# A change to a kernel

A Trainium2 kernel in raw Bass. Each change is traced through the code before it is run; then its result is given, and at the end why.

## The inputs

From the reference program:

~~~python
D_MODEL = 1024
BATCH = 1
SEQ = 256
DEPTH = 2
CHUNK = 64
D_MIX = D_MODEL
D_LRU = D_MIX // 2
LRU_BLOCKS = 8
LRU_BLOCK = D_LRU // LRU_BLOCKS
CONV_WIDTH = 4
LRU_C = 8.0
D_ATTN = D_MIX - D_LRU
HEAD_DIM = 64
N_Q_HEADS = D_ATTN // HEAD_DIM
N_KV_HEADS = 2
Q_PER_KV = N_Q_HEADS // N_KV_HEADS
D_KV = N_KV_HEADS * HEAD_DIM
WINDOW = 128
WINDOW_CHUNKS = WINDOW // CHUNK
BAND = WINDOW_CHUNKS * CHUNK
ROT_DIM = HEAD_DIM // 4
ROPE_THETA = 500000.0
MASK_VALUE = -1e30
OFF_GATE = D_LRU
OFF_Q = 2 * D_LRU
OFF_K = OFF_Q + D_ATTN
OFF_V = OFF_K + D_KV
D_IN = OFF_V + D_KV
D_FF = 2816
N_EXPERTS = 8
TOP_K = 2
D_FF_EXPERT = 2816
MOE_BLOCK = 256
N_DENSE = (DEPTH + 1) // 2
N_MOE = DEPTH // 2
DEEPNORM_ALPHA = (2 * DEPTH) ** 0.25
DEEPNORM_BETA = (8 * DEPTH) ** -0.25
LN_EPS = 1e-5
kernel_name = 'hybrid_rglru_swa_moe_deepnorm'
F32 = jnp.float32
~~~

The reference program's inputs, by name, type and shape:

~~~text
x: float32 [1, 256, 1024]
ln1_g: float32 [2, 1024]
ln1_b: float32 [2, 1024]
w_in: float32 [2, 1024, 1792]
conv_w: float32 [2, 4, 512]
conv_b: float32 [2, 512]
lru_wa: float32 [2, 8, 64, 64]
lru_ba: float32 [2, 512]
lru_wx: float32 [2, 8, 64, 64]
lru_bx: float32 [2, 512]
lru_lambda: float32 [2, 512]
attn_sink: float32 [2, 8]
w_out: float32 [2, 1024, 1024]
ln2_g: float32 [2, 1024]
ln2_b: float32 [2, 1024]
ffn_w_gate: float32 [1, 1024, 2816]
ffn_w_up: float32 [1, 1024, 2816]
ffn_w_down: float32 [1, 2816, 1024]
router_w: float32 [1, 1024, 8]
router_b: float32 [1, 8]
exp_w_gate: float32 [1, 8, 1024, 2816]
exp_w_up: float32 [1, 8, 1024, 2816]
exp_w_down: float32 [1, 8, 2816, 1024]
~~~

## The kernel

This version passes the check below. Parts that the changes do not touch are left out, as marked.

~~~python
from contextlib import ExitStack
import numpy as np
import concourse.bass as bass
from concourse import mybir
F32 = mybir.dt.float32
F32R = mybir.dt.float32r
I32 = mybir.dt.int32
U32 = mybir.dt.uint32
ALU = mybir.AluOpType
ACT = mybir.ActivationFunctionType
AX = mybir.AxisListType.X
P = 128
T = 256
NT = T // P
D = 1024
KT = D // P
DEPTH = 2
DLRU = 512
CT = DLRU // P
TAPS = 4
HD = 64
NH = 8
NKV = 2
CH = 64
ROT = 16
F = 2816
FC = 256
NCH = F // FC
NE = 8
ALPHA = float((2 * DEPTH) ** 0.25)
# ... lines 31 to 38 left out
SPLIT = 3
HW = PW // 2
MIXP = 11
FFP = 3 * NCH
STREAM = 2 * MIXP + FFP
# ... lines 44 to 48 left out
STEP = {kc: i for i, kc in enumerate(FFORDER)}
# ... lines 50 to 52 left out
T_MID = STEP[("D", NCH - 2)]
# ... lines 54 to 65 left out
NJ = len(CLASSES)
# ... lines 67 to 94 left out
class Steps:
    def __init__(self, eng, sem):
        self.eng, self.sem, self.base, self.k = eng, sem, 0, 0
    def link(self, ins):
        self.mark(ins)
        self.settle()
    def mark(self, ins):
        self.k += 1
        ins.then_inc(self.sem, 1)
    def settle(self):
        self.eng.wait_ge(self.sem, self.base + self.k)
def build(nc, W, x_d, par_d, wbd_d, gb_d, cst_d, rt_d, out_d):
    with ExitStack() as ctx:
# ... lines 108 to 118 left out
        with nc.sbuf_tensor("ah", [P, KT * T], F32R) as ah:
# ... lines 120 to 126 left out
        ident = sb("ident", [P, P])
        par = sb("par", [P, DEPTH, PARW])
        cs = sb("cs", [P, NT, 2, ROT])
        nsp = sb("nsp", [P, 5, DEPTH, CT])
# ... lines 131 to 137 left out
        junk = sb("junk", [P, 11])
# ... lines 139 to 142 left out
        S = sb("S", [P, NT, P])
# ... lines 144 to 156 left out
        xTh = ah[:, :].rearrange("p (k t) -> p k t", k=KT)
# ... lines 158 to 164 left out
        avec = region(0, 1024, pat="p (c t) -> p c t", c=CT)
        up = region(1024, 1040, pat="p (c t) -> p c t", c=CT)
        tmp = region(1024, 1024, pat="p (c t) -> p c t", c=CT)
        uc = region(2064, 1024, pat="p (c t) -> p c t", c=CT)
        ri = region(3088, 2048, pat="p (g c t) -> p g c t", g=2, c=CT)
# ... lines 170 to 175 left out
        qT = region(8208, 1024, pat="p (r t) -> p r t", r=4)
        ropa = region(8208, 320, pat="p (t h n) -> p t h n", t=NT, h=10)
        ropb = region(8528, 320, pat="p (t h n) -> p t h n", t=NT, h=10)
        kT = region(9232, 640, pat="p (g t) -> p g t", g=NKV)
        vo = region(9872, 256, pat="p (t n) -> p t n", t=NT)
        ve = region(10128, 256, pat="p (t n) -> p t n", t=NT)
# ... lines 182 to 219 left out
        bank = ctx.enter_context(nc.psum_tensor("bank", [P, 8, 512], F32))
# ... lines 221 to 228 left out
        def low_of(p):
            return low_slot(place(p)[0])
# ... lines 231 to 235 left out
        used = sem("piece_used")
# ... lines 237 to 259 left out
        at_rdy = sem("at_rdy")
        v_rdy = sem("v_rdy")
        sq_rdy = sem("sq_rdy")
        ylru_rdy = sem("ylru_rdy")
        yh_rdy = sem("yh_rdy")
        yl_rdy = sem("yl_rdy")
        s_ps = sem("s_ps")
# ... lines 267 to 282 left out
        pt_sb = sem("pt_sb")
        pt2_sb = sem("pt2_sb")
# ... lines 285 to 328 left out
        SB = (0, 1, 7, 6)
# ... lines 330 to 333 left out
        def _(sp):
# ... lines 335 to 341 left out
            with sp.Fori(1, rounds) as r:
                for s in range(RING):
                    sp.wait_ge(used, r * (2 * RING) + 2 * (s + 1 - RING))
                    sp.dma_start(raw[s][:, :], W[bass.ds(r * RING + s, 1)].rearrange("a p n -> (a p) n")
                                 ).then_inc(raw_in[s], 16)
            for m in range(NJ * FFP):
                s = SEQ[m % SLOTS]
                if FREE <= m < RAW:
                    sp.wait_ge(used, 2 * (STREAM + m - RAW + 1))
# ... lines 351 to 354 left out
                elif m >= SLOTS:
                    kind, n, i = piece_of(m - SLOTS)
                    if kind == "W":
                        sp.wait_ge(used, 2 * (STREAM + n * FFP + i + 1))
# ... lines 359 to 364 left out
                if i == 0:
                    if J == 1:
                        sp.wait_ge(order_rdy, 1)
                    base = sp.value_load(jobs_i[0:1, J:J + 1], min_val=0, max_val=(NE - 1) * FFP)
# ... lines 369 to 372 left out
            with sp.If(extra > 0):
                with sp.Fori(0, extra) as x_:
                    base = sp.value_load(jobs_i[0:1, bass.ds(x_ + NJ, 1)], min_val=0, max_val=(NE - 1) * FFP)
# ... lines 376 to 389 left out
        def _(pool):
# ... lines 391 to 399 left out
            def job_tables():
# ... lines 401 to 463 left out
                def by_token(dst, values):
# ... lines 465 to 468 left out
                    return G.tensor_tensor(dst.unsqueeze(3), prod2[:, :, :, 0:1], prod2[:, :, :, 1:2], ALU.add)
# ... lines 470 to 475 left out
            for l in range(DEPTH):
# ... lines 477 to 479 left out
                if l == DEPTH - 1:
                    pool.wait_ge(ylru_rdy, 2 * DEPTH)
# ... lines 482 to 500 left out
        def _(pe):
# ... lines 502 to 506 left out
            def transpose_x(ph, t, groups=(0, 1)):
                for g in groups:
# ... lines 509 to 513 left out
                    for k in range(4):
                        last = nc.tensor.transpose(bank[:, xbank(t, g), k * P:(k + 1) * P],
                                                   x[:, t, (4 * g + k) * P:(4 * g + k + 1) * P], ident[:])
# ... lines 517 to 527 left out
            def mixer(l):
                p0 = l * (MIXP + FFP)
                def wslot(p):
                    s = p % SPLIT
                    return (whi[:, s, :].rearrange("p (k n) -> p k n", k=KT),
                            low_of(p).rearrange("p (k n) -> p k n", k=KT))
                def channels(p, b):
                    piece(p)
                    wh, wl = wslot(p)
                    for c in range(2):
                        for k in range(KT):
                            last = three(bank[:, b, c * T:(c + 1) * T], wh[:, k, c * P:(c + 1) * P],
                                         wl[:, k, c * P:(c + 1) * P], xTh[:, k, :], xTl[:, k, :], k == 0, k == KT - 1)
                            if c and k % 4 == 3:
                                last.then_inc(used, 1)
                def rows(p, b, t, first=False, ks=range(KT)):
                    wh, wl = wslot(p)
                    for k in ks:
# ... lines 546 to 549 left out
                        last = three(bank[:, b, t * 256:(t + 1) * 256], xTh[:, k, t * P:(t + 1) * P],
                                     xTl[:, k, t * P:(t + 1) * P], wh[:, k, :], wl[:, k, :], k == 0, k == KT - 1)
                        if t == NT - 1 and k % 4 == 3:
                            last.then_inc(used, 1)
                def gates(cp):
                    pe.wait_ge(wbd_in, 16 * (l + 1))
                    pe.wait_ge(uc_rdy, CT * l + 2 * cp + 2)
# ... lines 557 to 585 left out
                def heads(j):
                    return lambda t, k: (xTh[:, 2 * j + k, t * P:(t + 1) * P], xTl[:, 2 * j + k, t * P:(t + 1) * P])
# ... lines 588 to 592 left out
                pe.wait_ge(rope_rdy, l + 1)
                for b in range(2):
                    for r in range(2):
                        for t in range(NT):
                            last = nc.tensor.transpose(bank[:, 3 + b, r * T + t * P:r * T + (t + 1) * P],
                                                       qkv[:, t, (2 * b + r) * P:(2 * b + r + 1) * P], ident[:])
                    last.then_inc(qT_ps, 1)
                for g in range(NKV):
                    for t in range(NT):
                        last = nc.tensor.transpose(bank[:, 2, g * T + t * P:g * T + (t + 1) * P],
                                                   kd[:, t, g, :], ident[:])
                last.then_inc(qT_ps, 1)
# ... lines 605 to 638 stand in the diff
                    for r in range(4):
                        last = nc.tensor.transpose(bank[:, SB[b], r * P:(r + 1) * P], pr[:, b, r, :], ident[:])
                    last.then_inc(pt_ps, 1)
                pe.wait_ge(yl_rdy, 4 * l + 2)
                second(0, 0)
                second(0, 1)
# ... lines 645 to 665 stand in the diff
                        pe.wait_ge(yl_rdy, 4 * l + j + 1)
                        down(p0 + 7 + j, heads(j), False, j == 3, t)
            def down(p, act_t, first, last_piece, t):
                for k in range(2):
                    piece(p, k)
                    last = downmm(p % SPLIT, low_of(p), k, act_t(t, k), first and k == 0, last_piece and k == 1, t)
                    if t == NT - 1:
# ... lines 673 to 689 stand in the diff
            def gate_up(slot, wlow, half, k, th, tl, t, b):
                wh = whi[:, slot, k * 512:(k + 1) * 512]
                wl = wlow[:, k * 512:(k + 1) * 512]
                kk = 4 * half + k
                return three(bank[:, b, :], th[:, kk, t * P:(t + 1) * P], tl[:, kk, t * P:(t + 1) * P],
                             wh, wl, kk == 0, kk == KT - 1)
            def transpose_h(src, nt):
                for t in range(nt):
                    for k in range(2):
                        last = nc.tensor.transpose(bank[:, 6 + t, k * P:(k + 1) * P], src(t, k), ident[:])
                last.then_inc(hT_ps, 1)
            def dense():
                def gate_up_tile(i, half, t):
                    for k in range(4):
                        if k % 2 == 0:
                            piece(MIXP + i, k // 2)
                        last = gate_up((MIXP + i) % SPLIT, low_of(MIXP + i), half, k, xTh, xTl, t, t)
# ... lines 707 to 713 left out
                        if t == NT - 1 and k % 2:
                            last.then_inc(used, 1)
# ... lines 716 to 721 left out
                for t in range(NT):
                    if t == 0:
                        transpose_x(1, t)
                    for half in range(2):
                        split_ready(1, t, half)
                        gate_up_tile(half, half, t)
                for i, (kind, c) in enumerate(FFORDER[:T_MID]):
                    if i < 2:
                        continue
                    for t in range(NT):
                        if kind == "D":
# ... lines 733 to 737 left out
                            down(MIXP + i, lambda t, k: (hh[:, t, k * P:(k + 1) * P], hl[:, t, k * P:(k + 1) * P]),
# ... lines 739 to 748 left out
                def half(p, k, c, t):
                    piece(p, k)
                    last = downmm(p % SPLIT, low_of(p), k, part(c)(t, k), False, c == NCH - 1 and k == 1, t)
                    if t == NT - 1:
                        last.then_inc(used, 1)
                def turn_last(t):
                    pe.wait_ge(h_rdy, NT * (NCH - 1) + t + 1)
                    for k in range(2):
                        last = nc.tensor.transpose(bank[:, 6 + t, k * P:(k + 1) * P], hs[:, t, k * P:(k + 1) * P],
                                                   ident[:])
                    last.then_inc(hT_ps if t else hT0_ps, 1)
                p = MIXP + T_MID
                pe.wait_ge(hTl_rdy, NCH - 1)
                turn_last(0)
                half(p, 0, NCH - 2, 0)
                turn_last(1)
                half(p, 1, NCH - 2, 0)
                pe.wait_ge(hTl0_rdy, 1)
                down(p + 1, part(NCH - 1), False, True, 0)
                half(p, 0, NCH - 2, 1)
                half(p, 1, NCH - 2, 1)
# ... lines 770 to 785 left out
            def turn_rows(J):
                pe.wait_ge(xr_sb, J)
                for j in range(4):
                    last = nc.tensor.transpose(bank[:, 5, j * P:(j + 1) * P], xr[:, j * P:(j + 1) * P], ident[:])
# ... lines 790 to 794 left out
            def scatter_narrow(t):
                for n in range(2):
                    r = slice(n * NARROW, (n + 1) * NARROW)
                    nc.tensor.matmul(bank[:, 4 + n, :], ST[r, t, :], yh[r, 0:512], start=True, stop=False,
                                     skip_group_check=True)
                for n in range(2):
                    r = slice(n * NARROW, (n + 1) * NARROW)
                    nc.tensor.matmul(bank[:, 4 + n, :], ST[r, t, :], yl[r, 0:512], start=False, stop=True,
                                     skip_group_check=True).then_inc(sc_ps, 1)
            def narrow_piece(kind, c, slot, h):
                w = piece_slot(slot)
# ... lines 806 to 855 left out
            def wide_job(J, n, first):
# ... lines 857 to 859 left out
                for i, (kind, c) in enumerate(FFORDER):
                    slot = (STREAM + n * FFP + i) % SPLIT
                    wl = low_slot(home(J, i)[0])
                    for h in range(2):
# ... lines 864 to 879 left out
                        last.then_inc(used, 1)
# ... lines 881 to 885 left out
            def narrow_job(J, n, wide_before, wide_after):
# ... lines 887 to 891 left out
                def turn_h(c):
                    pe.wait_ge(h_rdy, J * NCH + (NT * NCH + c + 1))
                    for n in range(2):
                        last = nc.tensor.matmul(bank[n * NARROW:(n + 1) * NARROW, 6, 0:P],
                                                he[:, n * NARROW:(n + 1) * NARROW], ident[:], start=True, stop=True)
                    last.then_inc(hT_ps, 1)
                for i, (kind, c) in enumerate(FFORDER):
                    slot, there = home(J, i)
                    pe.wait_ge(raw_in[slot], there)
                    for h in range(2):
# ... lines 902 to 907 left out
                        last = narrow_piece(kind, c, slot, h)
                        if h:
                            last.then_inc(freed, 1)
                        if i == T_MID and h == 0:
# ... lines 912 to 957 left out
            def spread(jobs):
                pe.wait_ge(st_sb, jobs)
                pe.wait_ge(y_tail, 1)
                for t in range(NT):
                    for n in range(2):
                        r = slice(n * NARROW, (n + 1) * NARROW)
# ... lines 964 to 972 left out
        def _(act):
            act.dma_start(ident[:], cst_d[:, 0:P]).then_inc(ident_in, 16)
            def hi_half(p, h):
                if p == 0 and h == 0:
                    act.wait_ge(first_half, 16)
                elif h == 0 or p == 0:
                    act.wait_ge(raw_in[place(p)[0]], place(p)[1])
                if p >= SPLIT:
                    act.wait_ge(used, 2 * (p - SPLIT) + h + 1)
                nc.scalar.activation(whi[:, p % SPLIT, h * HW:(h + 1) * HW], piece_slot(place(p)[0])[:, h * HW:(h + 1) * HW],
                                     ACT.Copy).then_inc(hi_rdy, 1)
            def hi(p):
                for h in range(2):
                    hi_half(p, h)
            def split_x(ph, t):
                for g in range(2):
                    act.wait_ge(xT_ps, 4 * ph + 2 * t + g + 1)
                    nc.scalar.activation(xTh[:, 4 * g:4 * g + 4, t * P:(t + 1) * P],
                                         bank[:, xbank(t, g), :].rearrange("p (k t) -> p k t", k=4),
                                         ACT.Copy).then_inc(xTh_rdy, 1)
            def std(ph, then_hi):
                for t in range(NT):
                    act.wait_ge(var_rdy, NT * ph + t + 1)
                    if ph == 0:
                        act.wait_ge(eps_rdy, 1)
                    nc.scalar.activation(rstd[:, t:t + 1], mv[:, t, 1:2], ACT.Sqrt, bias=eps[:, 0:1]).then_inc(std_rdy, 1)
                    if t == 0 and then_hi:
                        hi_half(then_hi, 1)
                    if ph < 2:
                        split_x(ph + 1, t)
                    if ph == 2:
                        for g in range(2 - t):
                            act.wait_ge(xT_ps, 12 + 2 * t + g + 1)
                            nc.scalar.activation(xT[:, 4 * g:4 * g + 4, t * P:(t + 1) * P],
                                                 bank[:, xbank(t, g), :].rearrange("p (k t) -> p k t", k=4),
                                                 ACT.Copy).then_inc(xTa_rdy, 1)
            def mixer(l):
                p0 = l * (MIXP + FFP)
                if l == 0:
                    split_x(0, 0)
                    hi_half(0, 0)
                    hi_half(0, 1)
# ... lines 1015 to 1017 left out
                    nc.scalar.activation(nsp[:, 2], nsp[:, 1], ACT.Exp, scale=-1.0).then_inc(nsp_e, 1)
                hi(p0 + 2)
                def rows_out(j, b, o):
                    act.wait_ge(used, 2 * (p0 + j + 1))
                    nc.scalar.activation(qkv[:, :, o * 256:(o + 1) * 256],
                                         bank[:, b, :].rearrange("p (t n) -> p t n", t=NT),
                                         ACT.Copy).then_inc(qkv_sb, 1)
                    hi(p0 + j + 3)
                def sigmoids(cp):
                    for g in range(2):
                        b = cp if g == 0 else 7 - cp
                        act.wait_ge(gate_ps, 4 * l + 2 * cp + g + 1)
                        for c in range(2):
                            o = TAPS * CT + (1 + g) * CT + 2 * cp + c
                            last = nc.scalar.activation(ri[:, g, 2 * cp + c, :], bank[:, b, c * T:(c + 1) * T],
                                                        ACT.Sigmoid, bias=par[:, l, o:o + 1])
                        last.then_inc(sig_rdy, 1)
                rows_out(0, 2, 0)
                rows_out(1, 3, 1)
                for j in range(2):
                    act.wait_ge(used, 2 * (p0 + j + 3))
                    nc.scalar.activation(up[:, 2 * j:2 * j + 2, TAPS:TAPS + T],
                                         bank[:, j, :].rearrange("p (c t) -> p c t", c=2), ACT.Copy).then_inc(u_sb, 1)
                    hi(p0 + 5 + j)
                sigmoids(0)
                rows_out(4, 4, 2)
# ... lines 1044 to 1060 stand in the diff
                                         ACT.Copy).then_inc(qT_sb, 1)
# ... lines 1062 to 1076 stand in the diff
                    act.wait_ge(s_max, 5 * l + b + 1)
                    for r in range(4):
                        n = 4 * b + r
                        last = nc.scalar.activation(pr[:, b, r, :], bank[:, SB[b], r * P:(r + 1) * P], ACT.Exp,
                                                    bias=sm[:, 1, n:n + 1], scale=0.125, accum_out=sm[:, 2, n:n + 1])
                    last.then_inc(s_exp, 1)
                    if b == 2:
                        act.wait_ge(s_max, 5 * l + 5)
                        nc.scalar.activation(sm[:, 3, :], sm[:, 3, :], ACT.Exp).then_inc(es_rdy, 1)
                hi(p0 + 9)
                for b in range(2):
                    act.wait_ge(pt_ps, 4 * l + b + 1)
                    nc.scalar.activation(pt[:, b], bank[:, SB[b], :].rearrange("p (r q) -> p r q", r=4),
                                         ACT.Copy).then_inc(pt_sb, 1)
                for g in range(2):
                    act.wait_ge(o_ps, 2 * l + g + 1)
                    nc.scalar.activation(xTh[:, 4 + 2 * g:6 + 2 * g, :],
                                         bank[:, g, :].rearrange("p (r t) -> p r t", r=2), ACT.Copy).then_inc(yh_rdy, 1)
                    hi_half(p0 + 10, g)
                hi(p0 + 11)
                nc.scalar.activation(junk[:, 2 * l:2 * l + 1], ident[:, 0:1], ACT.Sqrt)
                hi_half(p0 + 12, 0)
                std(2 * l, p0 + 12)
            def dense():
                def high_h(c):
                    act.wait_ge(hT_ps, c + 1)
                    nc.scalar.activation(hbuf[c % 2][0], bank[:, 6:8, 0:FC], ACT.Copy).then_inc(hTh_rdy, 1)
                def high_last(t):
# ... lines 1105 to 1108 left out
                    nc.scalar.activation(hbuf[(NCH - 1) % 2][0][:, t, :], bank[:, 6 + t, 0:FC],
                                         ACT.Copy).then_inc(hTh_rdy if t else hTh0_rdy, 1)
                nc.scalar.activation(junk[:, 4:5], ident[:, 0:1], ACT.Silu)
                for i in range(FFP):
# ... lines 1113 to 1115 left out
                    if i in H_AT:
# ... lines 1117 to 1119 left out
                        for t in range(0 if c else 1, NT):
                            if c == NCH - 1 and t == 0:
                                act.wait_ge(gu0_ps, 2)
                            else:
                                act.wait_ge(used, 2 * (MIXP + STEP[("B", c)] + 1))
                            nc.scalar.activation(hs[:, t, :], bank[:, t, 0:FC], ACT.Silu).then_inc(silu_rdy, 1)
                    if i in HT_AT:
                        high_h(HT_AT[i])
                    if i < NT:
                        act.wait_ge(x_rdy, 2 * (i + 1))
                        for n in range(2):
                            nc.scalar.activation(bank[:, 2 + 2 * i + n, :], x[:, i, n * 512:(n + 1) * 512], ACT.Copy,
                                                 scale=ALPHA).then_inc(seed_rdy, 1)
                    if i == T_MID:
                        high_last(0)
# ... lines 1135 to 1144 stand in the diff
            nc.scalar.activation(junk[:, 6:7], ident[:, 0:1], ACT.Exp)
            act.wait_ge(tw_in, 1)
            nc.scalar.activation(tw[:, 1, :], tw[:, 0, :], ACT.Exp).then_inc(tw_e, 1)
            for t in range(NT):
                nc.scalar.activation(acc[:, t, :], x[:, t, :], ACT.Copy, scale=ALPHA).then_inc(acc0_rdy, 1)
            def rows_wide(J, n):
                for b in range(2):
                    act.wait_ge(xg_ps, 2 * J + b + 1)
                    nc.scalar.activation(xgh[:, 4 * b:4 * b + 4], bank[:, 4 + b, :].rearrange("p (k s) -> p k s", k=4),
                                         ACT.Copy).then_inc(xgh_rdy, 1)
            def rows_out(J):
                act.wait_ge(tab_rdy, 3)
                act.wait_ge(xg_ps, 2 * J + 1)
                nc.scalar.activation(xr, bank[:, 4, :], ACT.Copy).then_inc(xr_sb, 1)
            def rows_narrow(J):
                act.wait_ge(xg_ps, 2 * J + 2)
                nc.scalar.activation(xg[:].rearrange("p (n j) s -> p n j s", n=2),
                                     bank[:, 5, :].rearrange("p (j n s) -> p n j s", j=4, n=2),
                                     ACT.Copy).then_inc(xg_sb, 1)
            def expert_split(J, n, i, h):
# ... lines 1165 to 1167 left out
                act.wait_ge(used, 2 * (q - SPLIT) + h + 1)
                nc.scalar.activation(whi[:, q % SPLIT, h * HW:(h + 1) * HW], piece_slot(home(J, i)[0])[:, h * HW:(h + 1) * HW],
                                     ACT.Copy).then_inc(hi_rdy, 1)
            def copy_ST(J):
                act.wait_ge(st_ps, J + 1)
                nc.scalar.activation(ST[:], bank[:, 7, 0:2 * P].rearrange("p (t n) -> p t n", t=NT),
                                     ACT.Copy).then_inc(st_sb, 1)
            def y_high(J, wide_before):
                if wide_before:
                    nc.scalar.activation(yh[:], bank[:, 2:4, :].rearrange("p b n -> p (b n)"), ACT.Copy).then_inc(yh_sb, 1)
                else:
                    nc.scalar.activation(yh[:, 0:512], bank[:, 2, :], ACT.Copy).then_inc(yh_sb, 1)
            def wide_job(J, n, first):
                def high_h(c):
                    act.wait_ge(hT_ps, NCH + J * NCH + c + 1)
                    nc.scalar.activation(hth[:, c % 2, :], bank[:, 6, 0:FC], ACT.Copy).then_inc(hTh_rdy, 1)
                def silu(c):
                    act.wait_ge(used, 2 * (STREAM + n * FFP + STEP[("B", c)] + 1))
                    act.wait_ge(hT_ps, NCH + J * NCH + c)
                    nc.scalar.activation(he[:], bank[:, c % 2, 0:FC], ACT.Silu).then_inc(silu_rdy, 1)
                for i in range(FFP):
# ... lines 1189 to 1201 left out
                    for h in range(2):
                        if i + 2 < FFP:
                            expert_split(J, n, i + 2, h)
                        if i == T_MID and h == 0:
# ... lines 1206 to 1208 left out
            def narrow_job(J, n, wide_before, next_wide):
# ... lines 1210 to 1212 left out
                def turned(c):
                    act.wait_ge(hT_ps, J * NCH + (NCH + c + 1))
                    nc.scalar.activation(hT[:, c % 2, 0:P], bank[:, 6, 0:P], ACT.Copy).then_inc(hT_sb, 1)
# ... lines 1216 to 1218 left out
                for i in range(FFP):
                    if i == 0:
                        if wide_before:
                            act.wait_ge(used, 2 * (STREAM + (n + 1) * FFP))
# ... lines 1223 to 1231 left out
                    if i == T_MID:
# ... lines 1233 to 1240 left out
            nc.scalar.activation(junk[:, 5:6], ident[:, 0:1], ACT.Silu)
# ... lines 1242 to 1251 left out
            nc.scalar.activation(y32, bank[:, 2, :], ACT.Copy).then_inc(y_tail, 1)
            nc.scalar.activation(junk[:, 3:4], ident[:, 0:1], ACT.Sqrt)
            for t in range(NT):
# ... lines 1255 to 1258 left out
                nc.scalar.activation(rstd[:, t:t + 1], mv[:, t, 1:2], ACT.Sqrt, bias=eps[:, 0:1],
                                     scale=1.0 / D).then_inc(std_rdy, 1)
            act.wait_ge(rs_rdy, 1)
            for n in range(2):
                act.wait_ge(xc_rdy, n + 1)
                nc.scalar.activation(acc[:, 0, n * 512:(n + 1) * 512], bank[:, LB[n], :], ACT.Copy,
                                     scale=rstd[:, 0:1]).then_inc(xs_rdy, 1)
# ... lines 1266 to 1269 left out
        def _(dve):
            chain = Steps(dve, dve_step)
            link = chain.link
            V = nc.vector
            def lo_half(p, h):
# ... lines 1275 to 1278 left out
                V.tensor_tensor(low_of(p)[:, h * HW:(h + 1) * HW], piece_slot(place(p)[0])[:, h * HW:(h + 1) * HW],
                                whi[:, p % SPLIT, h * HW:(h + 1) * HW].bitcast(F32),
# ... lines 1281 to 1284 left out
            def split_x(ph, t):
                for g in range(2):
                    dve.wait_ge(xTh_rdy, 4 * ph + 2 * t + g + 1)
                    V.tensor_tensor(xTl[:, 4 * g:4 * g + 4, t * P:(t + 1) * P],
                                    bank[:, xbank(t, g), :].rearrange("p (k t) -> p k t", k=4),
                                    xTh[:, 4 * g:4 * g + 4, t * P:(t + 1) * P].bitcast(F32),
# ... lines 1291 to 1295 left out
            def halves(t):
                return [(bank[:, 2 + 2 * t + n, :], slice(n * 512, (n + 1) * 512)) for n in range(2)]
# ... lines 1298 to 1300 left out
            def norm(ph, last_piece):
                def sums(t):
                    if t == 0:
                        dve.wait_ge(y0_ps, ph + 1)
                    else:
                        dve.wait_ge(used, 2 * last_piece)
                    for n, (y, at) in enumerate(halves(t)):
                        chain.mark(V.bn_stats(bnst[:, t, n, :], y))
                def stats(t):
                    chain.settle()
                    V.bn_aggr(mv[:, t, :], bnst[:, t].rearrange("p a b -> p (a b)")).then_inc(var_rdy, 1)
                def scale(t):
                    dve.wait_ge(var_rdy, NT * ph + t + 1)
                    dve.wait_ge(gb_in, 16 * (ph + 1))
                    for y, at in halves(t):
                        chain.mark(V.scalar_tensor_tensor(y, y, mv[:, t, 0:1], gb[:, 0, at], ALU.subtract, ALU.mult))
# ... lines 1317 to 1323 left out
                scale(0)
# ... lines 1325 to 1330 left out
                scale(1)
# ... lines 1332 to 1335 left out
            def softplus():
                dve.wait_ge(par_in, 16)
                lam = par[:, :, TAPS * CT + 3 * CT:TAPS * CT + 4 * CT]
                link(V.tensor_scalar(nsp[:, 0], lam, -1.0, None, ALU.mult))
                V.tensor_tensor(nsp[:, 1], nsp[:, 0], lam, ALU.max).then_inc(nsp_rdy, 1)
            def softplus_series():
                dve.wait_ge(nsp_e, 1)
                y, s, s2, q = nsp[:, 2], nsp[:, 3], nsp[:, 4], nsp[:, 1]
# ... lines 1344 to 1352 left out
                link(V.tensor_scalar(s, nsp[:, 0], 0.0, 8.0, ALU.max, ALU.mult))
                link(V.scalar_tensor_tensor(q, q, 16.0, s, ALU.mult, ALU.add))
                V.tensor_scalar(nsp[:, 0], q, -1.0, None, ALU.mult).then_inc(nsp_rdy, 1)
            def mixer(l):
                p0 = l * (MIXP + FFP)
# ... lines 1358 to 1362 left out
                V.memset(kT[:, :, 0:CH], 0.0).then_inc(dve_step, 1)
                V.memset(ve[CH:P, 0, :], 0.0).then_inc(dve_step, 1)
                chain.k += 3
                dve.wait_ge(dve_step, chain.base + chain.k)
# ... lines 1367 to 1377 left out
                chain.mark(V.tensor_scalar(sm[:, 4, :], sink, -1.0, None, ALU.mult))
                lo(p0 + 3)
                lo(p0 + 4)
                for j in range(2):
                    dve.wait_ge(u_sb, 2 * l + j + 1)
                    for tap in range(TAPS):
                        for c in (2 * j, 2 * j + 1):
                            w = pl[:, tap * CT + c:tap * CT + c + 1]
                            src = up[:, c, 1 + tap:1 + tap + T]
                            if tap == 0:
                                V.tensor_scalar(uc[:, c, :], src, w, pl[:, TAPS * CT + c:TAPS * CT + c + 1],
                                                ALU.mult, ALU.add).then_inc(chain.sem, 1)
                                chain.k += 1
                            else:
                                dve.wait_ge(chain.sem, chain.base + chain.k - 1)
                                ins = V.scalar_tensor_tensor(uc[:, c, :], src, w, uc[:, c, :], ALU.mult, ALU.add)
                                if tap == TAPS - 1:
                                    ins.then_inc(uc_rdy, 1)
                                    if c % 2 == 0:
                                        dve.wait_ge(chain.sem, chain.base + chain.k)
                                else:
                                    ins.then_inc(chain.sem, 1)
                                    chain.k += 1
# ... lines 1401 to 1404 left out
                heads = qkv[:, :, 0:10 * HD].rearrange("p t (h d) -> p t h d", h=10)
                for t in range(NT):
                    for a, dst in ((0, ropa), (1, ropb)):
                        tab = cs[:, t, a, :].unsqueeze(1).broadcast_to([P, 10, ROT])
                        link(V.tensor_tensor(dst[:, t], heads[:, t, :, 0:ROT], tab, ALU.mult))
                for t in range(NT):
                    link(V.tensor_tensor(heads[:, t, :, 0:8], ropa[:, t, :, 0:8], ropb[:, t, :, 8:16], ALU.subtract))
                    link(V.tensor_tensor(heads[:, t, :, 8:16], ropa[:, t, :, 8:16], ropb[:, t, :, 0:8], ALU.add))
                    for g in range(NKV):
                        src = qkv[:, t, 512 + g * HD:512 + (g + 1) * HD].unsqueeze(1).broadcast_to([P, 2, HD])
                        link(V.tensor_copy(kd[:, t, g, :].rearrange("p (a d) -> p a d", a=2), src))
                link(V.tensor_copy(vo[:], qkv[:, :, 640:768]))
                link(V.tensor_copy(ve[0:CH, :, :], qkv[0:CH, :, 640:768]))
                V.tensor_copy(ve[CH:P, 1, :], qkv[CH:P, 0, 640:768]).then_inc(rope_rdy, 1)
# ... lines 1419 to 1445 stand in the diff
                        lo_half(p0 + 8, 0)
                    sc = bank[:, SB[b], :].rearrange("p (r k) -> p r k", r=4)
                    dve.wait_ge(s_ps, 4 * l + b + 1)
                    if b < 2:
                        link(V.memset(sc[0:CH, :, CH:P], -8.0e30))
                    m = sm[:, 0, 4 * b:4 * b + 4]
                    link(V.tensor_reduce(m, sc, AX, ALU.max))
                    V.scalar_tensor_tensor(sm[:, 1, 4 * b:4 * b + 4], m, -0.125, sm[:, 4, 4 * b:4 * b + 4], ALU.mult,
                                           ALU.min).then_inc(s_max, 1)
                dve.wait_ge(s_max, 5 * l + 4)
                V.tensor_tensor(sm[:, 3, :], sink, sm[:, 1, :], ALU.add).then_inc(s_max, 1)
                lo_half(p0 + 8, 1)
                dve.wait_ge(es_rdy, l + 1)
                for heads_in in ((0, 1, 2), (3,)):
                    dve.wait_ge(s_exp, 4 * l + heads_in[-1] + 1)
                    cols = slice(4 * heads_in[0], 4 * heads_in[-1] + 4)
                    link(V.tensor_tensor(sm[:, 2, cols], sm[:, 2, cols], sm[:, 3, cols], ALU.add))
                    link(V.reciprocal(sm[:, 2, cols], sm[:, 2, cols]))
                    for b in heads_in:
                        V.tensor_tensor(pr[:, b], pr[:, b],
                                        sm[:, 2, 4 * b:4 * b + 4].unsqueeze(2).broadcast_to([P, 4, P]),
                                        ALU.mult).then_inc(p_rdy, 1)
                dve.wait_ge(pt_ps, 4 * l + 1)
                residual(0)
                for b in range(2, 4):
                    dve.wait_ge(pt_ps, 4 * l + b + 1)
                    V.tensor_copy(pt[:, b], bank[:, SB[b], :].rearrange("p (r q) -> p r q", r=4)).then_inc(pt2_sb, 1)
                for g in range(2):
                    lo_half(p0 + 9, g)
                    dve.wait_ge(yh_rdy, 4 * l + 3 + g)
                    V.tensor_tensor(xTl[:, 4 + 2 * g:6 + 2 * g, :], bank[:, g, :].rearrange("p (r t) -> p r t", r=2),
                                    xTh[:, 4 + 2 * g:6 + 2 * g, :].bitcast(F32), ALU.subtract).then_inc(yl_rdy, 1)
                lo(p0 + 10)
                dve.wait_ge(used, 2 * (p0 + 9))
                residual(1)
                if l == 0:
                    lo_half(p0 + MIXP, 0)
                norm(2 * l, p0 + MIXP)
            def dense():
                def low_h(c):
                    dve.wait_ge(hTh_rdy, c + 1)
                    hh, hl = hbuf[c % 2]
                    V.tensor_tensor(hl, bank[:, 6:8, 0:FC], hh.bitcast(F32), ALU.subtract).then_inc(hTl_rdy, 1)
                def low_last(t):
# ... lines 1490 to 1496 left out
                for i in range(FFP):
# ... lines 1498 to 1503 left out
                    if MIXP + i + 2 in POOL_PIECES:
                        continue
                    if i == T_MID:
                        low_last(0)
                    lo_half(MIXP + i + 2, 0)
                    if i == T_MID:
                        low_last(1)
                    lo_half(MIXP + i + 2, 1)
                norm(1, MIXP + FFP)
# ... lines 1513 to 1520 left out
            for t in range(NT):
                chain.mark(V.max(mx8[:, t, :], lg[:, t, :]))
            chain.settle()
            for t in range(NT):
                chain.mark(V.max_index(ix8[:, t, :].bitcast(U32), mx8[:, t, :], lg[:, t, :]))
            chain.settle()
# ... lines 1527 to 1536 left out
            def tables():
# ... lines 1538 to 1543 left out
                for t in range(NT):
                    link(V.tensor_scalar(wt_e[:, t], oh[:, 0, t, :], tw[:, 2, t:t + 1], None, ALU.mult))
                    ins = V.scalar_tensor_tensor(wt_e[:, t], oh[:, 1, t, :], tw[:, 3, t:t + 1], wt_e[:, t],
# ... lines 1547 to 1564 left out
            def expert_split(n, i, h):
# ... lines 1566 to 1569 left out
                V.tensor_tensor(low_slot(s)[:, h * HW:(h + 1) * HW], piece_slot(s)[:, h * HW:(h + 1) * HW],
                                whi[:, q % SPLIT, h * HW:(h + 1) * HW].bitcast(F32), ALU.subtract).then_inc(lo_rdy, 1)
# ... lines 1572 to 1579 left out
            def wide_job(J, n, first):
# ... lines 1581 to 1587 left out
                for i in range(FFP):
# ... lines 1589 to 1598 left out
                    for h in range(2):
                        if i + 2 < FFP:
                            expert_split(n, i + 2, h)
                        if i == T_MID and h == 0:
# ... lines 1603 to 1657 left out
            chain.sem, chain.base, chain.k = dve_tail, 0, 0
# ... lines 1659 to 1672 left out
            for t in range(NT):
                dve.wait_ge(std_rdy, NT * 3 + t + 1)
                V.reciprocal(rstd[:, t:t + 1], rstd[:, t:t + 1]).then_inc(rs_rdy, 1)
                for n in range(2):
                    y = bank[:, LB[2 * t + n], :]
                    ins = V.scalar_tensor_tensor(y, y, mv[:, t, 0:1], gbx[:, 0, n * 512:(n + 1) * 512],
# ... lines 1679 to 1688 left out
def pack_weights(v):
    W = np.empty((NPIECE, P, PW), np.float32)
    at = 0
    def ff(wg, wu, wd, at):
# ... lines 1693 to 1695 left out
        for i, (kind, c) in enumerate(FFORDER):
            if kind == "D":
                W[at + i] = d[c].transpose(1, 0, 2).reshape(P, PW)
            else:
                h = "AB".index(kind)
                dst = W[at + i].reshape(P, 4, 2, FC)
# ... lines 1702 to 1720 left out
def kernel(**inputs):
# ... lines 1722 to 1724 left out
    W = pack_weights(v)
# ... lines 1726 to 1766 left out
~~~

## The check

Each version is built for the chip and then run in the instruction-level simulator with its race detector on. The run must end, and the outputs must be finite and agree with the reference within bounds. A version can fail by a data race, a semaphore race, a deadlock, NaN or inf, wrong values, a read of memory that it has not written, or a refusal by the build. The simulator fills memory that was never written with NaN and refuses most reads of bytes that still belong to an earlier tile.

## Change 1, to the kernel above

~~~diff
--- before.py
+++ after.py
@@ -605,34 +605,40 @@
                 pe.wait_ge(sig_rdy, 4 * (l + 1))
                 channels(p0 + 6, 6)
                 pe.wait_ge(qT_sb, 3 * (l + 1))
-                for b in range(4):
-                    t, s = b // 2, b % 2
-                    d0 = s * HD
-                    if SB[b] == 6:
+                for t in range(NT):
+                    if t:
                         pe.wait_ge(gelu_rdy, 2 * (l + 1))
+                    q = 2 * t
                     for r in range(4):
                         g = r // 2
-                        q = 2 * t
-                        dst = bank[:, SB[b], r * P:(r + 1) * P]
-                        nc.tensor.matmul(dst[0:64, 0:64], qT[d0:d0 + HD, r, q * CH:(q + 1) * CH],
-                                         kT[d0:d0 + HD, g, (q + 1) * CH:(q + 2) * CH],
-                                         start=True, stop=True)
+                        for s in range(2):
+                            d = slice(s * HD, (s + 1) * HD)
+                            nc.tensor.matmul(bank[0:64, SB[2 * t + s], r * P:r * P + 64],
+                                             qT[d, r, q * CH:(q + 1) * CH], kT[d, g, (q + 1) * CH:(q + 2) * CH],
+                                             start=True, stop=True)
+                        for s in range(2):
+                            d = slice(s * HD, (s + 1) * HD)
+                            last = nc.tensor.matmul(bank[64:128, SB[2 * t + s], r * P:(r + 1) * P],
+                                                    qT[d, r, (q + 1) * CH:(q + 2) * CH],
+                                                    kT[d, g, (q + 1) * CH:(q + 3) * CH], start=True, stop=True)
+                            if r == 3 and t == 0:
+                                last.then_inc(s_ps, 1)
                         if t:
-                            nc.tensor.matmul(dst[0:64, 64:128], qT[d0:d0 + HD, r, q * CH:(q + 1) * CH],
-                                             kT[d0:d0 + HD, g, q * CH:(q + 1) * CH],
-                                             start=True, stop=True)
-                        last = nc.tensor.matmul(dst[64:128, :], qT[d0:d0 + HD, r, (q + 1) * CH:(q + 2) * CH],
-                                                kT[d0:d0 + HD, g, (q + 1) * CH:(q + 3) * CH],
-                                                start=True, stop=True)
-                    last.then_inc(s_ps, 1)
+                            for s in range(2):
+                                d = slice(s * HD, (s + 1) * HD)
+                                last = nc.tensor.matmul(bank[0:64, SB[2 * t + s], r * P + 64:(r + 1) * P],
+                                                        qT[d, r, q * CH:(q + 1) * CH], kT[d, g, q * CH:(q + 1) * CH],
+                                                        start=True, stop=True)
+                                if r == 3:
+                                    last.then_inc(s_ps, 1)
                 pe.wait_ge(gelu_rdy, 2 * l + 1)
                 pe.wait_ge(yl_rdy, 4 * l + 1)
                 for t in range(NT):
                     down(p0 + 7, heads(0), True, False, t)
-                def second(k, t):
+                def second(k, t, ns=(0, 1)):
                     piece(p0 + 8, k)
-                    last = downmm((p0 + 8) % SPLIT, low_of(p0 + 8), k, heads(1)(t, k), False, False, t)
-                    if t == NT - 1:
+                    last = downmm((p0 + 8) % SPLIT, low_of(p0 + 8), k, heads(1)(t, k), False, False, t, ns)
+                    if t == NT - 1 and 1 in ns:
                         last.then_inc(used, 1)
                 def turn_p(b):
                     pe.wait_ge(p_rdy, 4 * l + b + 1)
@@ -645,21 +651,22 @@
                 second(1, 0)
                 turn_p(0)
                 turn_p(1)
-                second(1, 1)
+                second(1, 1, (0,))
                 turn_p(2)
                 turn_p(3)
                 for g in range(NKV):
                     for t in range(NT):
-                        for s in range(2):
-                            if g == 0:
-                                pe.wait_ge(pt2_sb if t else pt_sb, 2 * l + s + 1)
-                            for half, v in ((0, ve), (1, vo)):
+                        if g == 0:
+                            pe.wait_ge(pt2_sb if t else pt_sb, 2 * l + 2)
+                        for half, v in ((0, ve), (1, vo)):
+                            for s in range(2):
                                 dst = bank[s * HD:(s + 1) * HD, g, :].rearrange("p (r t) -> p r t", r=2)
                                 c0 = t * P + half * CH
                                 last = nc.tensor.matmul(dst[:, :, c0:c0 + CH], v[:, t, g * HD:(g + 1) * HD],
                                                         pt[:, 2 * t + s, 2 * g:2 * g + 2, half * CH:(half + 1) * CH],
                                                         start=True, stop=True)
                     last.then_inc(o_ps, 1)
+                second(1, 1, (1,))
                 for t in range(NT):
                     pe.wait_ge(res_rdy, 4 * l + 2 * t + 2)
                     for j in range(2, 4):
@@ -673,17 +680,17 @@
                         last.then_inc(used, 1)
                 if last_piece and t == 0:
                     last.then_inc(y0_ps, 1)
-            def downmm(slot, wlow, k, parts, st, en, t):
+            def downmm(slot, wlow, k, parts, st, en, t, ns=(0, 1)):
                 sh, sl = parts
                 wh = whi[:, slot, k * HW:(k + 1) * HW]
                 wl = wlow[:, k * HW:(k + 1) * HW]
-                for n in range(2):
+                for n in ns:
                     nc.tensor.matmul(bank[:, 2 + 2 * t + n, :], sh, wh[:, n * 512:(n + 1) * 512], start=st, stop=False,
                                      skip_group_check=True)
-                for n in range(2):
+                for n in ns:
                     nc.tensor.matmul(bank[:, 2 + 2 * t + n, :], sh, wl[:, n * 512:(n + 1) * 512], start=False,
                                      stop=False, skip_group_check=True)
-                for n in range(2):
+                for n in ns:
                     last = nc.tensor.matmul(bank[:, 2 + 2 * t + n, :], sl, wh[:, n * 512:(n + 1) * 512], start=False,
                                             stop=en, skip_group_check=True)
                 return last
@@ -1044,17 +1051,23 @@
                 sigmoids(1)
                 act.wait_ge(nsp_rdy, 2)
                 act.wait_ge(sig_rdy, 4 * (l + 1))
-                for c in range(CT):
-                    nc.scalar.activation(avec[:, c, :], ri[:, 0, c, :], ACT.Exp, scale=nsp[:, 0, l, c:c + 1])
-                for c in range(CT):
-                    last = nc.scalar.activation(tmp[:, c, :], ri[:, 0, c, :], ACT.Tanh, scale=nsp[:, 1, l, c:c + 1])
-                last.then_inc(at_rdy, 1)
+                for g in range(2):
+                    for c in (2 * g, 2 * g + 1):
+                        nc.scalar.activation(avec[:, c, :], ri[:, 0, c, :], ACT.Exp, scale=nsp[:, 0, l, c:c + 1])
+                    for c in (2 * g, 2 * g + 1):
+                        last = nc.scalar.activation(tmp[:, c, :], ri[:, 0, c, :], ACT.Tanh,
+                                                    scale=nsp[:, 1, l, c:c + 1])
+                    last.then_inc(at_rdy, 1)
                 nc.scalar.activation(junk[:, 7 + l:8 + l], ident[:, 0:1], ACT.Sqrt)
                 def gelu(j):
                     act.wait_ge(used, 2 * (p0 + 6 + j))
                     nc.scalar.activation(gel[:, 2 * j:2 * j + 2, :],
                                          bank[:, 5 + j, :].rearrange("p (c t) -> p c t", c=2),
                                          ACT.Gelu_apprx_tanh).then_inc(gelu_rdy, 1)
+                for g in range(2):
+                    act.wait_ge(v_rdy, 2 * l + g + 1)
+                    nc.scalar.activation(ri[:, 0, 2 * g:2 * g + 2], tmp[:, 2 * g:2 * g + 2], ACT.Sqrt).then_inc(sq_rdy, 1)
+                gelu(0)
                 for b in range(2):
                     act.wait_ge(qT_ps, 3 * l + b + 1)
                     nc.scalar.activation(qT[:, 2 * b:2 * b + 2, :], bank[:, 3 + b, :].rearrange("p (r t) -> p r t", r=2),
@@ -1062,15 +1075,12 @@
                 act.wait_ge(qT_ps, 3 * l + 3)
                 nc.scalar.activation(kT[:, :, CH:CH + T], bank[:, 2, :].rearrange("p (g t) -> p g t", g=NKV),
                                      ACT.Copy).then_inc(qT_sb, 1)
-                act.wait_ge(v_rdy, l + 1)
-                nc.scalar.activation(ri[:, 0], tmp[:], ACT.Sqrt).then_inc(sq_rdy, 1)
-                gelu(0)
-                gelu(1)
                 for g in range(2):
                     act.wait_ge(ylru_rdy, 2 * l + g + 1)
                     nc.scalar.activation(xTh[:, 2 * g:2 * g + 2, :], tmp[:, 2 * g:2 * g + 2, :],
                                          ACT.Copy).then_inc(yh_rdy, 1)
                     if g == 0:
+                        gelu(1)
                         nc.scalar.activation(junk[:, 9 + l:10 + l], ident[:, 0:1], ACT.Exp)
                 hi(p0 + 8)
                 for b in range(4):
@@ -1135,10 +1145,11 @@
                     hi_half(MIXP + i + 2, 0)
                     if i == T_MID:
                         high_last(1)
-                    if i == FFP - 1:
+                    if i < FFP - 1:
+                        hi_half(MIXP + i + 2, 1)
+                    if i == T_MID:
                         nc.scalar.activation(junk[:, 1:2], ident[:, 0:1], ACT.Sqrt)
-                    hi_half(MIXP + i + 2, 1)
-                std(1, None)
+                std(1, MIXP + FFP + 1)
             mixer(0)
             dense()
             mixer(1)
@@ -1419,27 +1430,37 @@
                 lo(p0 + 7)
                 dve.wait_ge(sig_rdy, 4 * (l + 1))
                 link(V.tensor_tensor(ri[:, 1], ri[:, 1], uc[:], ALU.mult))
-                dve.wait_ge(at_rdy, l + 1)
-                link(V.tensor_tensor(ri[:, 0], avec[:], avec[:], ALU.mult))
-                V.scalar_tensor_tensor(tmp.rearrange("p c t -> p (c t)"), ri[:, 0].rearrange("p c t -> p (c t)"), 1.0,
-                                       tmp.rearrange("p c t -> p (c t)"), ALU.add, ALU.mult).then_inc(v_rdy, 1)
+                for g in range(2):
+                    h = slice(2 * g, 2 * g + 2)
+                    dve.wait_ge(at_rdy, 2 * l + g + 1)
+                    link(V.tensor_tensor(ri[:, 0, h], avec[:, h], avec[:, h], ALU.mult))
+                    V.scalar_tensor_tensor(tmp[:, h].rearrange("p c t -> p (c t)"),
+                                           ri[:, 0, h].rearrange("p c t -> p (c t)"), 1.0,
+                                           tmp[:, h].rearrange("p c t -> p (c t)"), ALU.add, ALU.mult).then_inc(v_rdy, 1)
                 def low_y(g):
                     dve.wait_ge(yh_rdy, 4 * l + g + 1)
                     V.tensor_tensor(xTl[:, 2 * g:2 * g + 2, :], tmp[:, 2 * g:2 * g + 2, :],
                                     xTh[:, 2 * g:2 * g + 2, :].bitcast(F32), ALU.subtract).then_inc(yl_rdy, 1)
-                dve.wait_ge(sq_rdy, l + 1)
-                link(V.tensor_tensor(ri[:, 1], ri[:, 1], ri[:, 0], ALU.mult))
-                for g in range(2):
-                    for c in (2 * g, 2 * g + 1):
-                        V.tensor_tensor_scan(tmp[:, c, :], avec[:, c, :], ri[:, 1, c, :], 0.0, ALU.mult,
-                                             ALU.add).then_inc(chain.sem, 1)
-                        chain.k += 1
-                    if g:
-                        low_y(0)
-                    dve.wait_ge(chain.sem, chain.base + chain.k)
+                def inputs(g):
+                    h = slice(2 * g, 2 * g + 2)
+                    dve.wait_ge(sq_rdy, 2 * l + g + 1)
+                    link(V.tensor_tensor(ri[:, 1, h], ri[:, 1, h], ri[:, 0, h], ALU.mult))
+                def scan(c):
+                    chain.mark(V.tensor_tensor_scan(tmp[:, c, :], avec[:, c, :], ri[:, 1, c, :], 0.0, ALU.mult, ALU.add))
+                def gated(g):
+                    chain.settle()
                     dve.wait_ge(gelu_rdy, 2 * l + g + 1)
                     V.tensor_tensor(tmp[:, 2 * g:2 * g + 2, :], tmp[:, 2 * g:2 * g + 2, :], gel[:, 2 * g:2 * g + 2, :],
                                     ALU.mult).then_inc(ylru_rdy, 1)
+                inputs(0)
+                scan(0)
+                scan(1)
+                inputs(1)
+                gated(0)
+                scan(2)
+                low_y(0)
+                scan(3)
+                gated(1)
                 for b in range(4):
                     if b == 1:
                         low_y(1)
~~~

### Trace

1. Hunks in diff order.
   - PE scores: loop over `t`, `r`, `s`; banks `SB` = 0, 1, 7, 6; `s_ps`; the `gelu_rdy` wait moves ahead of all of `t == 1`.
   - PE `second`/`downmm`: new `ns`, banks 4 and 5; `used` only when `1 in ns`.
   - PE values: `s` becomes innermost, banks 0 and 1; `pt_sb`/`pt2_sb` waited to `2 * l + 2`; `second(1, 1, (1,))` follows.
   - ACT gates: `at_rdy` and `sq_rdy` now twice per layer; Sqrt and `gelu(0)` ahead of the qT copies; `gelu(1)` moved behind the first `xTh` copy.
   - ACT dense: last `hi_half` moved into `std(1, MIXP + FFP + 1)`; Sqrt preload at `T_MID`.
   - DVE: `v_rdy` twice per layer; scans, `gated` and `low_y` reordered.

2. Scores: can different row tiles hit one bank? At t=0, s=0 uses operand partitions 0..63 and bank 0; s=1 uses 64..127 and bank 1. At t=1 the banks are 7 and 6. Each bank therefore sees one row tile only, so the Trainium skill's PSUM collision between row tiles does not arise. For t=1, q=2, the key slice is 192:320, inside 320 columns.

3. `s_ps`: at t=0, r=3 the second `s` loop increments after bank 0, then after bank 1. At t=1, r=3 the added third loop increments after bank 7, then bank 6. The count is 4 per layer, in b order. Matmuls complete in program order (TensorE page), so each count covers all earlier writes to its bank. The unwritten part of banks 0 and 1 gets `V.memset(sc[0:CH, :, CH:P], -8.0e30)`. This closes.

4. `second(1, 1, (0,))` then `(1,)`: bank 4 gets its three products first, bank 5 its three later. No start flag is set, so nothing is cleared. `used` rises once, in the second call. ACT's `hi_half(p0 + 10, g)` needs only 2*(p0+7)+g+1, already met, so `o_ps` coming first makes no cycle. The values matmuls use the same K with output partitions 0..63 or 64..127, which are column tiles, each a complete start/stop group.

5. Halved recurrence, layer 0. ACT Exp/Tanh on channels 0,1 raise `at_rdy` to 1; DVE then writes `ri[:, 0, 0:2]` and `tmp[:, 0:2]` while ACT works on channels 2,3, which are disjoint. `v_rdy` 1 lets ACT write `ri[:, 0, 0:2]`; `sq_rdy` 1 lets `inputs(0)` read it. `scan` overwrites `tmp` only after Sqrt read it. `gated` settles the marked scans first. The thresholds 2l+g+1 agree with two increments per layer.

6. Cycle among gelu and ylru? `gelu(0)` is issued before the `ylru_rdy` wait; `gated(0)` needs `gelu_rdy` 1; ACT then copies and issues `gelu(1)`; `gated(1)` needs 2. PE's t=1 scores wait for 2, and `gelu(1)` needs only piece p0+6, which PE runs before the scores. No cycle.

7. Which waits did `gelu(1)` carry for its neighbours? It holds `act.wait_ge(used, 2 * (p0 + 6 + j))`, for j=1 used >= 2*(p0+7), meaning piece p0+6 is finished. Formerly ACT ran `gelu(0)`, `gelu(1)` and only then `xTh[:, 2 * g:2 * g + 2, :]` copies. Now the g=0 copy comes first.

8. Who reads those bytes? `channels(p0 + 6, 6)` passes `xTh[:, k, :], xTl[:, k, :]` for k = 0..7, in both c passes. The g=0 copy overwrites k = 0 and 1 with recurrence output. With l=0, p0=0, piece 6 must be done: used >= 14.
   - ACT's waits before the copy: `gelu(0)` gives used >= 12, which is piece 5.
   - `qT_ps` reaches 3 after the key transposes, which PE issues before `channels(p0 + 6, 6)`.
   - `ylru_rdy` 1 comes from DVE `gated(0)`, which stands behind DVE's waits for `sq_rdy` and `gelu_rdy` 1, again piece 5.
   - The earlier `hi(p0 + 7)` needs used up to 2*(p0+5).
   - `hi(p0 + 8)` comes after the copies.

   No printed wait carries completion of piece 6 to ACT. PE waits `sig_rdy` before these channels and `qT_sb` after them; neither holds ACT back.

9. Could DVE's left-out `lo_half` waits supply it? `lo(p0 + 7)` precedes the recurrence, and its waits are in left-out lines; the printed side only shows it paired with `hi(p0 + 7)`, three pieces behind. Nothing printed names piece 6. `low_y(0)` has the same exposure: it waits `yh_rdy` 1 and writes `xTl[:, 0:2]`, which piece 6 also reads. Both accesses are unordered with PE; the engines run independently, and the Trainium overview calls unsynchronised access to the same memory a hazard. The c=1 pass of piece 6 is the likeliest to read overwritten rows.

10. Second group: the g=1 copy comes after `gelu(1)`, so `xTh[:, 2:4]` is ordered behind used 2*(p0+7). The fault is confined to group 0, in both layers.

11. Does the early `gelu(0)` overwrite `gel` bytes still in use? The `gel` region line is left out. The gap 5136..8208 is 3072 words, the sum of qkv 1536, kd 512 and gel 1024, so separate placement fits. It stays open without weighing on the verdict.

12. Dense tail: at i = FFP-1 ACT skips the second half of piece MIXP+FFP+1 and enters `std`, which waits `var_rdy` 3 before `hi_half(then_hi, 1)`. DVE runs `lo_half(MIXP + i + 2, 1)` before `norm(1, ...)`, unless `POOL_PIECES` holds that piece. If DVE handles it, DVE needs the high half while ACT needs the statistics, and both stop. The members of `POOL_PIECES` and the waits in `lo_half` are left out, so this is a possible deadlock, later in the run.

13. Ranking: the unordered `xTh` write against piece 6's reads follows from printed lines and occurs in layer 0's mixer. The possible deadlock lies in the dense layer and depends on unseen lines. The forecast is a data race on `xTh[:, 0:2]`, with `xTl[:, 0:2]` alongside.

Verdict before the run: it fails with a data race (chance of passing: 8 in 100).

### Result

The version failed with a data race.

~~~text
RaceCondition: Single-core race (core 0)
WRITE(ah) without proper synchronization with prior op READ(ah) which is PE instruction #366, but this WRITE is only synchronized with PE instructions through #339.
Prior Instruction I-3100 :  PE Matmult out=[dt.float32@bank_set+3328:[[4096, 128], [1, 256]]] in=[dt.float32r@ah_set:[[2048, 128], [1, 256]], dt.float32r@low6_set+128:[[2048, 128], [1, 128]]] start_tensor_calc=False stop_tensor_calc=False tile_size=(128, 128) tile_position=(0, 0) 
Current Instruction I-9032 : ACT Activation wait:S[ylru_rdy]>=1 out=[dt.float32r@ah_set:[[2048, 128], [1, 512]]] in=[dt.float32@scr_set+1024:[[10384, 128], [1, 512]], 0, 1, 0] func=ActivationFunctionType.Copy  update:S[yh_rdy]++1
~~~

## Trying a fix

Step 8 found this: output offset 3328 is bank 6, second channel half, so PE #366 is piece `p0 + 6` reading `ah` at k = 0. ACT's `ylru_rdy` >= 1 copy overwrites it. ACT needs `used` >= `2 * (p0 + 7)` first; `low_y(0)` inherits that through `yh_rdy`.

~~~diff
--- before.py
+++ after.py
@@ -1076,4 +1076,5 @@
                 nc.scalar.activation(kT[:, :, CH:CH + T], bank[:, 2, :].rearrange("p (g t) -> p g t", g=NKV),
                                      ACT.Copy).then_inc(qT_sb, 1)
+                act.wait_ge(used, 2 * (p0 + 7))
                 for g in range(2):
                     act.wait_ge(ylru_rdy, 2 * l + g + 1)
~~~

The wait orders both `xTh` copies, and `low_y` behind them, after every read of piece `p0 + 6`. PE reaches that piece before it needs `qT_sb`, and nothing it waits for there comes from the copies, so no cycle is added. `gelu(1)` keeps its new place. The main risk is the dense tail of step 12: if DVE splits piece `MIXP + FFP + 1` itself, ACT and DVE would deadlock. `POOL_PIECES` is left out and likely prevents it. Chance of passing: 77 in 100.

The patched version passed the check.

The pass confirms that `act.wait_ge(used, 2 * (p0 + 7))` supplies the missing order and adds no deadlock in the simulator; the patched version was not run on a chip. The patch cures the fault. It gives up the g = 0 copy running beside piece 6, which was never safe, and keeps the rest of the change. The forecast's reading of `POOL_PIECES` rests on left-out lines.

## Why change 1 failed

The deciding rule comes from the message: a write needs synchronization with the earlier reads of its bytes. The Trainium skill's overview likewise calls unsynchronised access to the same memory by independent engines a real hazard. Before the change `gelu(1)` stood ahead of both copies, and its `act.wait_ge(used, 2 * (p0 + 6 + j))` kept them behind piece 6. A chip could feed recurrence output into the gate projection; not run.

The trace in hindsight. The forecast was right. Step 8 decided it: it listed the copy's waits, stopped at used >= 12 against the 14 needed, and picked the reads at k = 0 and 1. Step 9 named the c = 1 pass.

Steps 9, 11 and 12 rested partly on left-out lines (`lo_half`, the `gel` region, `POOL_PIECES`). The message settles step 9 for the ACT write: nothing unseen ordered it. The possible deadlock of step 12 is in lines the patch leaves unchanged, and the patched version passed, so in the simulator it does not occur. The `xTl` exposure in step 9 was not reported; the new `used` wait covers it through `yh_rdy`.

To carry over. When an overwrite of a buffer is moved ahead of another instruction on its engine, check whether that instruction's wait was what ordered the overwrite behind another engine's last reads of the buffer.
